# A change to a kernel

A Trainium2 kernel in Tile. Each change is traced through the code before it is run; then its result is given, and at the end why.

## The inputs

From the reference program:

~~~python
D_MODEL = 1024
BATCH = 1
SEQ = 512
DEPTH = 2
HG_HEADS = 4
HG_DIM = 64
HG_WIDTH = HG_HEADS * HG_DIM
HG_CHUNK = 64
ATT_HEADS = 4
ATT_DIM = 64
ATT_WIDTH = ATT_HEADS * ATT_DIM
IDX_HEADS = 8
IDX_DIM = 64
TOPK_MAX = 256
Q_BLOCK = 128
ROPE_THETA = 10000.0
SSM_HEADS = 8
SSM_HEADDIM = 64
SSM_WIDTH = SSM_HEADS * SSM_HEADDIM
SSM_GROUPS = 2
SSM_STATE = 128
SSM_CONV = 4
SSM_CHUNK = 128
CONV_CH = SSM_WIDTH + 2 * SSM_GROUPS * SSM_STATE
MIX_WIDTH = HG_WIDTH + ATT_WIDTH + SSM_WIDTH
IN_SPLITS = (HG_WIDTH, HG_WIDTH, HG_WIDTH, HG_WIDTH,
             ATT_WIDTH, ATT_DIM, ATT_DIM, IDX_HEADS * IDX_DIM, IDX_DIM, IDX_HEADS,
             SSM_WIDTH, CONV_CH, SSM_HEADS)
IN_WIDTH = (4 * HG_WIDTH + ATT_WIDTH + 2 * ATT_DIM + IDX_HEADS * IDX_DIM + IDX_DIM + IDX_HEADS
            + SSM_WIDTH + CONV_CH + SSM_HEADS)
D_FF = 2816
EPS = 1e-6
NEG_BIG = -1e30
kernel_name = "hybrid_hgrn2_dsa_ssd_macaron_adaln"
_drawn_inputs = setup_inputs
def setup_inputs(seed: int = 0) -> dict:
    key = jax.random.key(seed)
    ks = jax.random.split(key, 24)
    f32 = jnp.float32
    def nrm(k, shape, s):
        return jax.random.normal(k, shape, f32) * s
    x = nrm(ks[0], (BATCH, SEQ, D_MODEL), 1.0)
    c = nrm(ks[1], (BATCH, D_MODEL), 1.0)
    w_ada = nrm(ks[2], (DEPTH, D_MODEL, 9 * D_MODEL), 0.5 * D_MODEL ** -0.5)
    b_ada = nrm(ks[3], (DEPTH, 9 * D_MODEL), 0.02)
    norm_g = 1.0 + nrm(ks[4], (DEPTH, 3, D_MODEL), 0.05)
    w_ffn_gu = nrm(ks[5], (DEPTH, 2, D_MODEL, 2 * D_FF), D_MODEL ** -0.5)
    w_ffn_down = nrm(ks[6], (DEPTH, 2, D_FF, D_MODEL), D_FF ** -0.5)
    w_in = nrm(ks[7], (DEPTH, D_MODEL, IN_WIDTH), D_MODEL ** -0.5)
    w_out = nrm(ks[8], (DEPTH, MIX_WIDTH, D_MODEL), MIX_WIDTH ** -0.5)
    lb_logits = nrm(ks[9], (DEPTH, HG_WIDTH), 1.0)
    hg_norm_g = 1.0 + nrm(ks[10], (DEPTH, HG_WIDTH), 0.05)
    idx_k_norm_g = 1.0 + nrm(ks[11], (DEPTH, IDX_DIM), 0.05)
    idx_k_norm_b = nrm(ks[12], (DEPTH, IDX_DIM), 0.01)
    conv_w = nrm(ks[13], (DEPTH, SSM_CONV, CONV_CH), SSM_CONV ** -0.5)
    conv_b = nrm(ks[14], (DEPTH, CONV_CH), 0.01)
    dt0 = jnp.exp(jax.random.uniform(ks[15], (DEPTH, SSM_HEADS), f32, math.log(1e-3), math.log(1e-1)))
    dt_bias = dt0 + jnp.log(-jnp.expm1(-dt0))
    a_log = jnp.log(jax.random.uniform(ks[16], (DEPTH, SSM_HEADS), f32, 1.0, 16.0))
    d_skip = 1.0 + nrm(ks[17], (DEPTH, SSM_HEADS), 0.1)
    ssm_norm_g = 1.0 + nrm(ks[18], (DEPTH, SSM_WIDTH), 0.05)
    final_norm_g = 1.0 + nrm(ks[19], (D_MODEL,), 0.05)
    return {"x": x, "c": c, "w_ada": w_ada, "b_ada": b_ada, "norm_g": norm_g,
            "w_ffn_gu": w_ffn_gu, "w_ffn_down": w_ffn_down, "w_in": w_in, "w_out": w_out,
            "lb_logits": lb_logits, "hg_norm_g": hg_norm_g, "idx_k_norm_g": idx_k_norm_g,
            "idx_k_norm_b": idx_k_norm_b, "conv_w": conv_w, "conv_b": conv_b, "dt_bias": dt_bias,
            "a_log": a_log, "d_skip": d_skip, "ssm_norm_g": ssm_norm_g, "final_norm_g": final_norm_g}
def setup_inputs(seed=0):
    import zlib
    import numpy as np
    out = dict(_drawn_inputs(seed))
    spreads = {}
    factors = {'hg_norm_g': 7.421,
     'idx_k_norm_g': 8.0,
     'idx_k_norm_b': 8.0,
     'conv_b': 8.0,
     'd_skip': 3.173,
     'ssm_norm_g': 3.647}
    for name, (base, spread) in spreads.items():
        noise = np.random.default_rng([zlib.crc32(name.encode()), seed]).standard_normal(out[name].shape)
        drawn = base * np.exp(spread * noise) if base else spread * noise
        out[name] = __import__('jax').numpy.asarray(drawn.astype(out[name].dtype))
    for name, factor in factors.items():
        out[name] = (out[name] * factor).astype(out[name].dtype)
    return out
~~~

## The kernel

This version passes the check below. Parts that the changes do not touch are left out, as marked.

~~~python
import math
from contextlib import ExitStack
import numpy as np
import concourse.bacc as bacc
import concourse.bass as bass
import concourse.tile as tile
from concourse import mybir
from concourse.bass_utils import run_bass_kernel_spmd
F32 = mybir.dt.float32
F32R = mybir.dt.float32r
U8 = mybir.dt.uint8
AF = mybir.ActivationFunctionType
OP = mybir.AluOpType
AX = mybir.AxisListType
P = 128
D = 1024
S = 512
NF = D // P
NB = S // P
DEPTH = 2
DFF = 2816
NJ = DFF // P
EPS = 1e-6
NEG = -1e30
GONE = -3e38
TOPK = 128
IH = 8
# ... lines 28 to 37 stand in the diff
IDXLAT = 5.0
HP = 500
ORD = 'thas'
DORD = 'hiqvcCG'
HOLD = 2.5
RES = 4
EXLAT = 2.5
PTLAT = 4.5
STLAT = 10.0
DTAT = 'st'
IDXV = (1,)
LVE = 'VV'
LDG = 0
MTLAT = 12.0
KDLAT = 5.0
FP = (2,)
KT = (7, 10)
KO = (2, 3, 4, 5, 6, 7)
SLOTS = {"H": 16, "A": 14, "B": 9, "C": 18}
WBUF = 3
GF = (10, 11, 12)
NU = 18
DSPLIT = ((0, 6), (6, 11))
LEVELS = (64, 32, 16, 8, 4, 2, 1)
C_UP, C_LOW, C_NEG, C_COSF, C_SINF, C_COST, C_SINT, C_END = 0, 128, 256, 384, 896, 1408, 1536, 1664
V_BADA, V_NG, V_HGG, V_SSG, V_CW, V_CB, V_DS, V_END = 0, 72, 96, 98, 102, 134, 142, 146
R_KG, R_KB, R_DTB, R_ALOG, R_END = 0, 64, 128, 136, 144
def body(nc, tc, A):
    ctx = ExitStack()
    with ctx:
        pool = lambda name, bufs, **kw: ctx.enter_context(tc.tile_pool(name=name, bufs=bufs, **kw))
        cp = pool("consts", 1)
        wp = pool("weights", 4)
        ap = pool("acts", 1)
        sp = pool("small", 2)
        pm = pool("psmm", 2, space=bass.MemoryType.PSUM)
        pq = pool("pssm", 2, space=bass.MemoryType.PSUM)
        V, ACT, PE, GP = nc.vector, nc.scalar, nc.tensor, nc.gpsimd
        def act(tag, name, dt=F32, shape=(P, S)):
            return ap.tile(list(shape), dt, name=name, tag="act" + tag, bufs=SLOTS[tag])
        def mm(name, shape=(P, S)):
            return pm.tile(list(shape), F32, name=name, tag="mm")
        def sm(name, shape=(P, S)):
            return pq.tile(list(shape), F32, name=name, tag="sm", bufs=6)
        def pair(name):
            return [sm(name) for _ in range(2)]
        def blk(b):
            return slice(b * P, (b + 1) * P)
        with tc.high_priority(0):
            ident = cp.tile([P, P], F32, name="ident")
            nc.sync.dma_start(ident, A["ident"])
            cT = cp.tile([P, NF], F32, name="cT")
            nc.sync.dma_start(cT, A["cT"])
            vec = [cp.tile([P, V_END], F32, name=f"vec{l}") for l in range(DEPTH)]
# ... lines 92 to 100 stand in the diff
        negm = cst[:, C_NEG:C_NEG + P]
        cosF = cst[:, C_COSF:C_COSF + S]
        sinF = cst[:, C_SINF:C_SINF + S]
        cosT = cst[:, C_COST:C_COST + P].rearrange("p (b i) -> p b i", b=NB)
        sinT = cst[:, C_SINT:C_SINT + P].rearrange("p (b i) -> p b i", b=NB)
        fng = cp.tile([P, NF], F32, name="fng")
        masks = cp.tile([P, len(LEVELS), NB * 64], U8, name="masks")
        lbl = cp.tile([P, DEPTH, 2], F32, name="lbl")
        rows = [cp.tile([P, R_END], F32, name=f"rows{l}") for l in range(DEPTH)]
        def late_constants():
            nc.sync.dma_start(cst, A["cst"])
            nc.sync.dma_start(vec[1], A["vecs"][1])
            nc.sync.dma_start(fng, A["fng"])
            nc.sync.dma_start(lbl, A["lbl"])
            for l in range(DEPTH):
                nc.sync.dma_start(rows[l], A["rows"][l])
        ones = cp.tile([P, P], F32, name="ones")
        V.memset(ones, 1.0)
        mhalf = cp.tile([P, 16], F32, name="mhalf")
        V.memset(mhalf, -0.5)
        cond = cp.tile([P, NF], F32, name="cond")
        with tc.high_priority(0):
            ACT.activation(cond, cT, AF.Silu)
            crow = cp.tile([P, 2, S], F32, name="crow")
            for h in range(2):
                ps = mm("crowp")
                for k in range(4):
                    PE.transpose(ps[:, blk(k)], cond[:, 4 * h + k:4 * h + k + 1].to_broadcast([P, P]), ident)
                ACT.activation(crow[:, h], ps, AF.Copy)
        hst = [[cp.tile([P, P], F32, name=f"hst{i}{f}") for f in range(2)] for i in range(2)]
        for t in hst[0] + hst[1]:
            GP.memset(t, 0.0)
        lbs = cp.tile([P, DEPTH, 2, 2], F32, name="lbs")
# ... lines 134 to 140 stand in the diff
            V.tensor_add(t0, e0, e1)
            V.reciprocal(t0, t0)
            V.tensor_mul(e0, e0, t0)
            V.tensor_mul(e1, e1, t0)
            V.tensor_sub(lbs[:, 0, 0], e0, e0)
            V.tensor_add(t0, e0, e1)
            V.tensor_sub(lbs[:, 1, 0], t0, e0)
            for l in range(DEPTH):
                V.tensor_scalar(lbs[:, l, 1], lbs[:, l, 0], -1.0, 1.0, op0=OP.mult, op1=OP.add)
        mod = [cp.tile([P, NU, 4], F32, name=f"mod{l}") for l in range(DEPTH)]
# ... lines 151 to 189 stand in the diff
        ssq_t = {}
        def sumsq(f, h=slice(0, S), tag="C", eng=GP):
            sq = act(tag, "sq")
            ACT.activation(sq[:, h], X[f][:, h], AF.Square)
            if f == 0:
                ssq_t["t"] = sq
            else:
                (eng if f < NF - 1 else V).tensor_add(ssq_t["t"][:, h], ssq_t["t"][:, h], sq[:, h])
        def update(f, ps, gate, nxt, done, h=slice(0, S)):
            V.scalar_tensor_tensor(X[f][:, h], ps[:, h], gate, X[f][:, h], op0=OP.mult, op1=OP.add)
            if done:
                sumsq(f, h)
            if nxt:
                xsplit(*nxt, f)
        def scaled_x(f, h):
            ACT.activation(X[f][:, h], X[f][:, h], AF.Copy, scale=fng[:, f:f + 1])
        def finish(h, prb):
            rb = act("C", "rb", shape=(P, HS))
            ACT.activation(rb, prb, AF.Copy)
            for f in range(0, NF, 2):
                t = act("C", "fin", shape=(P, 2, HS))
                V.tensor_mul(t[:, 0], X[f][:, h], prb)
                if f in FP:
                    GP.tensor_mul(t[:, 1], X[f + 1][:, h], rb)
                else:
                    V.tensor_mul(t[:, 1], X[f + 1][:, h], prb)
                (nc.sync, nc.scalar)[f // 2 % 2].dma_start(A["out"][:, f:f + 2, h], t)
        def rstd(bs, tag):
            n = len(bs)
            ps = tag("msps", (P, n))
            for i, b in enumerate(bs):
                PE.matmul(ps[:, i:i + 1], ssq_t["t"][:, blk(b)], ones[:, 0:1], start=True, stop=True)
            rs = sp.tile([P, n], F32, name="rs")
            ssq_t["mean"] = V.tensor_scalar(rs, ps, 1.0 / D, EPS, op0=OP.mult, op1=OP.add).ins
            GP.tensor_tensor(rs, rs, mhalf[:, :n], op=OP.pow)
            return rs
        def spread_rows(rs, tag):
            n = rs.shape[-1]
            rb = tag("rsb", (P, n * P))
            for i in range(n):
                PE.transpose(rb[:, blk(i)], rs[:, i:i + 1].to_broadcast([P, P]), ident)
            return rb
        def first_tiles():
            hh = [act("H", "hhi", F32R) for f in range(NF)]
            hl = [act("H", "hlo", F32R) for f in range(NF)]
            return hh, hl
        ahead = []
        def xsplit(l, i, f):
            hi, lo = act("H", "xhi", F32R), act("H", "xlo", F32R)
            g = gsc[l][:, i, f:f + 1]
            ACT.activation(hi, X[f], AF.Copy, scale=g)
            V.scalar_tensor_tensor(lo, X[f], g, hi.bitcast(F32), op0=OP.mult, op1=OP.subtract)
            ahead.append((hi, lo))
        def lead(l, i, ws, ps):
            ts = []
            if LDG:
                with tc.high_priority(WAHEAD):
                    for wh, wl, raw in ws:
                        r4 = raw.rearrange("p (a b m) -> p a b m", a=4, b=2)
                        GP.tensor_tensor(r4, r4,
                                         mod[l][:, i * 6:i * 6 + 4, 1::2][:, :, :, None].to_broadcast([P, 4, 2, P]),
                                         op=OP.mult)
                        r = act("A", "shw", shape=(P, P))
                        V.tensor_reduce(r, raw.rearrange("p (q m) -> p m q", q=NF), axis=AX.X, op=OP.add)
                        ts.append(r)
            else:
                with tc.high_priority(WAHEAD):
                    for wh, wl, raw in ws:
                        t = act("A", "shw", shape=(P, P))
                        V.tensor_scalar(t, raw[:, blk(0)], shift_of(l, i, 0), None, op0=OP.mult)
                        for q in range(1, NF):
                            V.scalar_tensor_tensor(t, raw[:, blk(q)], shift_of(l, i, q), t, op0=OP.mult, op1=OP.add)
                        ts.append(t)
            pb = sm("pb", (P, 2))
            with tc.manual_schedule(engines={mybir.EngineType.PE}):
                for k, (xh, xl) in enumerate(ahead):
                    if k == KR[0]:
                        rs = rstd(range(NB), sm)
                    if k == KR[1]:
                        rb = act("C", "rb")
                        ACT.activation(rb, spread_rows(rs, sm), AF.Copy)
                    for (wh, wl, _), p in zip(ws, ps):
                        mm3(p, wh[:, blk(k)], wl[:, blk(k)], xh, xl, k == 0, k == NF - 1)
            for c, t in enumerate(ts):
                PE.matmul(pb[:, c:c + 1], t, ones[:, 0:1], start=True, stop=True)
            ahead.clear()
            sb = sp.tile([P, 2], F32, name="sb")
            V.tensor_copy(sb, pb)
            hh, hl, tt = [], [], []
            with tc.manual_schedule(engines={mybir.EngineType.DVE}):
                for f in range(NF + 1):
                    if f < NF:
                        hi, t = act("H", "hhi", F32R), act("C", "ht")
                        V.scalar_tensor_tensor(t, X[f], gsc[l][:, i, f:f + 1], rb, op0=OP.mult, op1=OP.mult)
                        ACT.activation(hi, t, AF.Identity, bias=shift_of(l, i, f))
                        hh.append(hi)
                        tt.append(t)
                    if f:
                        lo = act("H", "hlo", F32R)
                        V.scalar_tensor_tensor(lo, tt[f - 1], shift_of(l, i, f - 1), hh[f - 1].bitcast(F32),
                                               op0=OP.add, op1=OP.subtract)
                        hl.append(lo)
            return hh, hl, sb, rb
        def weights(src, n, keep=False, eng=None):
            with tc.high_priority(max(0, min(WAHEAD, tc.cur_priority - floor[0]))):
                raw = wp.tile([P, n], F32, name="wraw", tag="wraw")
                nc.sync.dma_start(raw, src)
                hi = wp.tile([P, n], F32R, name="whi", tag="whi", bufs=WBUF)
                lo = wp.tile([P, n], F32R, name="wlo", tag="wlo", bufs=WBUF)
                ACT.activation(hi, raw, AF.Copy)
                (eng or V).tensor_sub(lo, raw, hi.bitcast(F32))
            return (hi, lo, raw) if keep else (hi, lo)
        clk = [0.0]
        def tick(us):
            clk[0] += us
        def weave(dense, chains):
            when = lambda e: e[0]() if callable(e[0]) else e[0]
            src, todo = [0.0, dense], [[0.0, g] for g in chains]
            while src or todo:
                live = todo + ([src] if src else [])
                e = next((e for e in live if when(e) <= clk[0]), None)
                if e is None:
                    e = min(live, key=when)
                    assert when(e) < math.inf
                    clk[0] = when(e)
                r = next(e[1], e)
                if r is not e:
                    e[0] = r if callable(r) else clk[0] + (r or 0.0)
                elif e is src:
                    src = None
                else:
                    todo.remove(e)
        def mm3(ps, wh, wl, xh, xl, first, last):
            tick(0.681)
            PE.matmul(ps, wh, xh, start=first, stop=False)
            PE.matmul(ps, wh, xl, start=False, stop=False)
# ... lines 326 to 398 stand in the diff
                        pg, pu = mm("pg"), sm("pu")
                        with tc.issue_after(floor[1]):
                            wg, wu = [weights(A["wgu"][l, w, j, g], 1024) for g in range(2)]
                        for (wh, wl), ps in ((wg, pg), (wu, pu)):
# ... lines 403 to 414 stand in the diff
                    hi = act("A", "ahi", F32R)
                    if jj % 2 == 0:
                        lo2 = act("B", "alo", F32R, (P, 2, S))
# ... lines 418 to 426 stand in the diff
                for f in range(NF):
                    pd = mm("pd")
                    ws = [weights(A["wdn"][l, w, hf, f, :, j0 * P:j1 * P], (j1 - j0) * P) for j0, j1 in DSPLIT]
                    def down(h, j0, j1):
                        for j in range(j0, j1):
                            g = j >= DSPLIT[1][0]
                            wh, wl = ws[g]
                            c = blk(j - DSPLIT[g][0])
                            mm3(pd[:, h], wh[:, c], wl[:, c], ah[j][:, h], al[j][:, h], j == 0, j == n - 1)
                    gate = gate_of(l, i, f)
                    if hf == 0 or nxt or f < NF - 1:
                        down(slice(0, S), 0, n)
                        update(f, pd, gate, nxt if hf else None, hf)
                        if hf and nxt is None:
                            scaled_x(f, slice(0, S))
                    else:
                        with tc.manual_schedule(engines={mybir.EngineType.PE}):
                            down(half(0), 0, n)
                            update(f, pd, gate, None, hf, half(0))
                            scaled_x(f, half(0))
                            pd = mm("pd")
                            down(half(1), 0, KT[0])
                            rs = rstd((0, 1), sm)
                            down(half(1), KT[0], KT[1])
                            prb = spread_rows(rs, sm)
                            down(half(1), KT[1], n)
                            update(f, pd, gate, None, hf, half(1))
                            rs = rstd((2, 3), sm)
                            scaled_x(f, half(1))
                            with tc.issue_after(ssq_t["mean"]):
                                finish(half(0), prb)
                            finish(half(1), spread_rows(rs, sm))
                    next(side, None)
# ... lines 460 to 463 left out
        def mixer(l, nxt):
            iqp = pair("pq")
            hh, hl, sb, rb = lead(l, 1, [weights(A["winF"][l, 2 + c], 1024, True) for c in range(2)], iqp)
            with tc.manual_schedule(engines={mybir.EngineType.PE}):
                mixer_woven(l, nxt, iqp, hh, hl, sb, rb)
        def mixer_woven(l, nxt, iqp, hh, hl, sb, rb):
            vc, rw = vec[l], rows[l]
            at = {}
# ... lines 472 to 474 left out
            def mark(k, lat):
                at[k] = clk[0] + lat
            def need(*ks):
                return lambda: max(at.get(k, math.inf) for k in ks)
# ... lines 479 to 482 left out
            def fm(c):
                wh, wl = weights(A["winF"][l, c], 1024, eng=GP if c in GF else None)
                ps = mm("pf")
                for k in range(NF):
                    mm3(ps, wh[:, blk(k)], wl[:, blk(k)], hh[k], hl[k], k == 0, k == NF - 1)
                    yield
                return ps
            def tm_group(name, n, kc, evac):
                ws = [weights(A[name][l, q], kc * n) for q in range(NF // kc)]
                for bp in range(2):
                    pp = mm("pt", (P, 2, n))
                    for kk in range(NF):
                        wh, wl = ws[kk // kc]
                        k = kk % kc
                        wk = slice(k * n, (k + 1) * n)
                        for u in range(2):
                            b = 2 * bp + u
                            o = pp[:, u]
                            first = kk == 0 and u == 0
                            last = kk == NF - 1 and u == 1
                            g = dict(skip_group_check=True)
                            PE.matmul(o, hh[kk][:, blk(b)], wh[:, wk], start=first, stop=False, **g)
                            PE.matmul(o, hl[kk][:, blk(b)], wh[:, wk], start=False, stop=False, **g)
                            PE.matmul(o, hh[kk][:, blk(b)], wl[:, wk], start=False, stop=last, **g)
# ... lines 507 to 509 left out
            def rope_fm(ps, c=None, tag="A"):
                raw = act(tag, "rraw")
                if c is None:
                    ACT.activation(raw, ps, AF.Copy)
                else:
                    tc.keep_in_program_order(V.tensor_mul(raw, ps, rb))
                    ACT.activation(raw, raw, AF.Identity, bias=sb[:, c:c + 1])
                o = act(tag, "rope")
                for q in range(4):
                    d = q ^ 1
                    nc.scalar.dma_start(o[32 * q:32 * q + 32], raw[32 * d:32 * d + 32])
                V.tensor_tensor(o, o, sinF, op=OP.mult)
                GP.tensor_tensor(raw, raw, cosF, op=OP.mult)
                V.tensor_add(o, o, raw)
                return o
            kv = sp.tile([P, NB, 208], F32, name="kv", bufs=1)
            ak, av, ik, iw, dtr = (kv[:, :, c0:c1] for c0, c1 in ((0, 64), (64, 128), (128, 192), (192, 200), (200, 208)))
            iqr, aqr, kr_ = [], [], []
            def keys():
                V.tensor_scalar(iw, iw, IH ** -0.5 * 64 ** -0.5, None, op0=OP.mult)
                mean = sp.tile([P, NB], F32, name="lnm")
                V.tensor_reduce(mean, ik, axis=AX.X, op=OP.add)
                V.tensor_scalar(mean, mean, 1.0 / 64, None, op0=OP.mult)
                V.tensor_tensor(ik, ik, bc(mean, NB, 64), op=OP.subtract)
                lsq = act("A", "lsq", shape=(P, NB, 64))
                ACT.activation(lsq, ik, AF.Square)
                var = sp.tile([P, NB], F32, name="lnv")
                V.tensor_reduce(var, lsq, axis=AX.X, op=OP.add)
                V.tensor_scalar(var, var, 1.0 / 64, EPS, op0=OP.mult, op1=OP.add)
                GP.tensor_tensor(var, var, mhalf[:, :NB], op=OP.pow)
                V.tensor_tensor(ik, ik, bc(var, NB, 64), op=OP.mult)
                V.tensor_tensor(ik, ik, rw[:, None, R_KG:R_KG + 64].to_broadcast([P, NB, 64]), op=OP.mult)
                V.tensor_tensor(ik, ik, rw[:, None, R_KB:R_KB + 64].to_broadcast([P, NB, 64]), op=OP.add)
                t1 = sp.tile([P, NB, 32], F32, name="rt1")
                for src in (ik, ak):
                    kr = act("A", "kr", shape=(P, NB, 2, 64))
                    x1, x2 = src[:, :, 0:32], src[:, :, 32:64]
                    o1, o2 = kr[:, :, 0, 0:32], kr[:, :, 0, 32:64]
                    V.tensor_tensor(t1, x2, sinT, op=OP.mult)
                    V.tensor_tensor(o1, x1, cosT, op=OP.mult)
                    V.tensor_tensor(o1, o1, t1, op=OP.subtract)
                    V.tensor_tensor(t1, x1, sinT, op=OP.mult)
                    V.tensor_tensor(o2, x2, cosT, op=OP.mult)
                    V.tensor_tensor(o2, o2, t1, op=OP.add)
                    ACT.activation(kr[:, :, 1], kr[:, :, 0], AF.Copy)
                    kr_.append(kr)
# ... lines 556 to 560 left out
            def d_forget():
                kf.append(act("B", "kf", shape=(P, 2, S)))
                lf.append(act("B", "lf", shape=(P, 2, S)))
                for f in range(2):
# ... lines 565 to 567 left out
                    ACT.activation(k_, ps, AF.Sigmoid, scale=-1.0)
                    ub = lbs[:, l, 1, f:f + 1]
                    V.tensor_scalar(l_, l_, ub, lbs[:, l, 0, f:f + 1], op0=OP.mult, op1=OP.add)
# ... lines 571 to 600 left out
            def d_conv():
                for f in range(NF):
                    ps = yield from fm(10 + f)
                    raw, t = act("C", "xraw"), act("C", "xbc")
# ... lines 605 to 637 left out
            def topk():
# ... lines 639 to 652 left out
                last = [0.0]
# ... lines 654 to 683 left out
            def select():
                for j in range(1, NB):
# ... lines 686 to 689 left out
                    for r in range(TOPK // 8):
                        first = V.max(m8, acc[:, :n])
# ... lines 692 to 709 left out
            def hgrn():
# ... lines 711 to 743 left out
                ready = clk[0] + 6.0
                for li, m in enumerate(LEVELS):
                    xl = cur
# ... lines 747 to 762 left out
                    ready = nready
# ... lines 764 to 786 left out
                last = clk[0] + KDLAT
                for b in range(NB):
                    yield need_pair(last)
                    last = clk[0] + STLAT
# ... lines 791 to 825 left out
                    sq = sp.tile([P, 4, 64], F32, name="hsq")
# ... lines 827 to 834 left out
            def attends():
# ... lines 836 to 838 left out
                for j in range(NB):
# ... lines 840 to 842 left out
                    bias = negm if j == 0 else selb[j][:, :n]
# ... lines 844 to 899 left out
            def ssd():
# ... lines 901 to 942 left out
                def decays(b):
# ... lines 944 to 974 left out
                    for g in range(2):
                        mt = mts[:, g]
                        for r in range(4):
# ... lines 978 to 981 left out
                            else:
                                ACT.activation(mt[:, r], pr[g][:, blk(r)], AF.Relu, scale=-1.0,
                                               bias=acs[:, b, h:h + 1])
# ... lines 985 to 987 left out
                def outputs(b, prev, xdt, bt, mts, ready):
# ... lines 989 to 1018 left out
                    for g in range(2):
                        sq = sp.tile([P, 256], F32, name="ssq", bufs=1)
# ... lines 1021 to 1053 left out
            def ysplit(f0, tag):
# ... lines 1055 to 1060 left out
                for f in (f0, f0 + 1):
                    ps = pp[f - f0]
                    if tag == "B":
                        t = act("B", "yhl", F32R, (P, 2, S))
                        hi, lo = t[:, 0], t[:, 1]
                    else:
                        hi, lo = act(tag, "yhi", F32R), act(tag, "ylo", F32R)
# ... lines 1068 to 1076 left out
            def halves(name):
# ... lines 1078 to 1083 left out
            def project(ks, tile, load, nxt, last):
                for f in range(NF):
                    if not last and f == RES:
                        yield need("tail")
                    wh, wl, off = load(f)
# ... lines 1089 to 1115 left out
        spread = lambda us: [v for u in us for v in (0, u)]
# ... lines 1117 to 1152 left out
def lay_out(x, c, w_ada, b_ada, norm_g, w_ffn_gu, w_ffn_down, w_in, w_out, lb_logits, hg_norm_g,
            idx_k_norm_g, idx_k_norm_b, conv_w, conv_b, dt_bias, a_log, d_skip, ssm_norm_g, final_norm_g):
    C = np.ascontiguousarray
    fm = lambda v: v.reshape(-1, P).T
    I = {}
# ... lines 1158 to 1167 left out
    vecs, rows = [], []
# ... lines 1169 to 1182 left out
    hq, hf, hi, hg, aq, ak, av, iq, ik, iw, sz, sxbc, sdt = np.split(
# ... lines 1184 to 1202 left out
def build(I):
    nc = bacc.Bacc("TRN2", target_bir_lowering=False, num_devices=1,
                   dynamic_dma_scratch_size=2048)
    A = {k: nc.dram_tensor(k, v.shape, mybir.dt.from_np(v.dtype), kind="ExternalInput").ap() for k, v in I.items()}
    A["out"] = nc.dram_tensor("out", (P, NF, S), F32, kind="ExternalOutput").ap()
# ... lines 1208 to 1213 left out
    I = lay_out(**{k: np.asarray(v) for k, v in inputs.items()})
# ... lines 1215 to 1218 left out
~~~

## The check

Each version is built for the chip and then run in the instruction-level simulator with its race detector on. The run must end, and the outputs must be finite and agree with the reference within bounds. A version can fail by a data race, a semaphore race, a deadlock, NaN or inf, wrong values, a read of memory that it has not written, or a refusal by the build. The simulator fills memory that was never written with NaN and refuses most reads of bytes that still belong to an earlier tile. Tile gives a tile its slot at its first write; tiles of one tag take their slots in the order in which the code first writes them, while other ready work may be reordered; a deadlock over slots is found when the kernel is built.

## Change 1, to the kernel above

~~~diff
--- before.py
+++ after.py
@@ -28,10 +28,16 @@
 AH = 4
 SH = 8
 WAHEAD = 3000
-SEQ = "xwxwxwxxxxx"
-WE = (1, 0, 0, 1)
+EV = "s0 x0 w0 w1 s1 x1 w2 s2 x2 w3 s3 x3 w4 s4 x4 x5 s5 x6 x7 s6 s7 h0 w5 h1 w6 h2 w7 h3 h4 h5 h6 h7"
+BYTES = {"s": 0.52, "h": 0.52, "x": 0.26, "w": 0.52}
+RATE = 0.39
+DMA0 = 4.6
 KR = (4, 5)
 NA = 8
+AW = "BwwBwwB"
+RT = (2.0, 4.0)
+SQL = 1.5
+MANUAL = ("PE", "DVE", "Activation", "SP")
 SPACE = 1.6
 LEVLAT = 6.0
 ATTLAT = 6.5
@@ -92,9 +98,7 @@
             nc.sync.dma_start(vec[0], A["vecs"][0])
             X = []
             for f in range(NF):
-                t = cp.tile([P, S], F32, name=f"x{f}")
-                nc.sync.dma_start(t, A["xT"][:, f, :])
-                X.append(t)
+                X.append(cp.tile([P, S], F32, name=f"x{f}"))
         cst = cp.tile([P, C_END], F32, name="cst")
         upm = cst[:, C_UP:C_UP + P]
         lowm = cst[:, C_LOW:C_LOW + P]
@@ -134,7 +138,7 @@
         def lower_bounds():
             w = cp.tile([P, 4, 2], F32, name="lbw")
             e0, e1, t0 = w[:, 0], w[:, 1], w[:, 2]
-            V.tensor_tensor(t0, lbl[:, 0], lbl[:, 1], op=OP.max)
+            tc.keep_in_program_order(V.tensor_tensor(t0, lbl[:, 0], lbl[:, 1], op=OP.max))
             V.tensor_tensor(e0, lbl[:, 0], t0, op=OP.subtract)
             V.tensor_tensor(e1, lbl[:, 1], t0, op=OP.subtract)
             ACT.activation(w[:, 0:2], w[:, 0:2], AF.Exp)
@@ -151,39 +155,29 @@
         gsc = [cp.tile([P, 3, NF], F32, name=f"gsc{l}") for l in range(DEPTH)]
         gate_of = lambda l, i, f: mod[l][:, i * 6 + 4 + f // 4, f % 4:f % 4 + 1]
         shift_of = lambda l, i, f: mod[l][:, i * 6 + f // 2, 2 * (f % 2) + 1:2 * (f % 2) + 2]
-        def ada(l, u, first=False):
+        def ada(l, u):
             part = sp.tile([P, 4, 2], F32, name="adap", bufs=3)
             for q in range(8):
                 c, h = divmod(q, 2)
                 raw = act("C", "adaw")
-                dma = nc.sync.dma_start(raw, A["wada"][l, u, q]).ins
-                if first:
-                    floor[1] = dma
+                nc.sync.dma_start(raw, A["wada"][l, u, q])
                 V.scalar_tensor_tensor(raw, raw, 1.0, crow[:, h], op0=OP.mult, op1=OP.mult,
                                        accum_out=part[:, c, h:h + 1])
-                if first and q % 4 == 3:
-                    ada_fin(l, u, part, (c - 1, c + 1))
-                    yield
-            if not first:
-                ada_fin(l, u, part, (0, 4))
-        def ada_fin(l, u, part, cs):
-            c0, c1 = cs
-            m = mod[l][:, u, c0:c1]
-            V.tensor_add(m, part[:, c0:c1, 0], part[:, c0:c1, 1])
-            V.tensor_add(m, m, vec[l][:, V_BADA + 4 * u + c0:V_BADA + 4 * u + c1])
+            m = mod[l][:, u, :]
+            V.tensor_add(m, part[:, :, 0], part[:, :, 1])
+            V.tensor_add(m, m, vec[l][:, V_BADA + 4 * u:V_BADA + 4 * u + 4])
             i, r = divmod(u, 6)
             if r < 4:
-                f0, f1 = 2 * r + c0 // 2, 2 * r + c1 // 2
+                f0, f1 = 2 * r, 2 * r + 2
                 o = V_NG + i * NF
-                V.scalar_tensor_tensor(gsc[l][:, i, f0:f1], mod[l][:, u, c0:c1:2], 1.0,
+                V.scalar_tensor_tensor(gsc[l][:, i, f0:f1], mod[l][:, u, 0:4:2], 1.0,
                                        vec[l][:, o + f0:o + f1], op0=OP.add, op1=OP.mult)
             elif i != 1:
                 V.tensor_scalar(m, m, 0.5, None, op0=OP.mult)
         def ada_side(items):
             for it in items:
                 if it:
-                    for _ in ada(*it):
-                        pass
+                    ada(*it)
                 yield
         HS = S // 2
         half = lambda th: slice(th * HS, (th + 1) * HS)
@@ -326,73 +320,232 @@
             PE.matmul(ps, wl, xh, start=False, stop=last)
         floor = [0, None]
         def begin(pre):
-            with tc.high_priority(0):
-                for f in range(NF):
-                    sumsq(f, tag="A", eng=V)
-                rs = rstd(range(NB), mm)
-                rb = act("A", "rb")
-                ACT.activation(rb, spread_rows(rs, mm), AF.Copy)
-                hh, hl = first_tiles()
-                W = {}
-                def product(k, j):
+            first = {}
+            with tc.high_priority(0), tc.manual_schedule(engines=set(getattr(mybir.EngineType, e) for e in MANUAL)):
+                part = cp.tile([P, NF, 2], F32, name="part0")
+                b1 = cp.tile([P, 4, 2], F32, name="bada1")
+                V.tensor_scalar(b1, vec[0][:, V_BADA:V_BADA + 16].rearrange("p (u c) -> p u c", u=4)[:, :, 0::2],
+                                1.0, None, op0=OP.add)
+                tiles = [(0, 0), (0, 1), (1, 0), (1, 1), (2, 0), (2, 1), (3, 0), (3, 1)]
+                NL = 5
+                bank = [sm("pgu") for _ in range(6)]
+                bank += [None, None]
+                ss = mm("ssq")
+                W, XK, HK, raws, here, g_ok = {}, {}, {}, {}, set(), set()
+                av, todo, pend, cnt = {}, [], [], [0] * 8
+                t = dict(dve=5.0, dma=DMA0, pe=7.0)
+                nada = [0]
+                def dve(us, at=0.0):
+                    t["dve"] = max(t["dve"], at) + us
+                    return t["dve"]
+                def flush(keep=()):
+                    for f in pend[:]:
+                        pend.remove(f)
+                        f()
+                def product(n, k):
+                    if bank[n] is None:
+                        bank[n] = mm("pgu")
+                    wh, wl = W[n]
+                    xh, xl = (XK if n < NL else HK)[k]
                     b = blk(k % 4)
-                    for (wh, wl), ps in zip(W[j], pre[j]):
-                        mm3(ps, wh[k // 4][:, b], wl[k // 4][:, b], hh[k], hl[k], k == 0, k == NF - 1)
-                units = [ada(0, u, True) for u in range(4)]
-                k = 0
-                for step in SEQ:
-                    if step == "x":
-                        next(units[k // 2], None)
-                        t = act("A", "ht")
-                        GP.tensor_mul(t, X[k], rb)
-                        g = dict(scale=gsc[0][:, 0, k:k + 1], bias=shift_of(0, 0, k))
-                        ACT.activation(hh[k], t, AF.Identity, **g)
-                        ACT.activation(t, t, AF.Identity, **g)
-                        V.tensor_sub(hl[k], t, hh[k].bitcast(F32))
-                        for j in W:
-                            product(k, j)
-                        k += 1
+                    mm3(bank[n], wh[k // 4][:, b], wl[k // 4][:, b], xh, xl, cnt[n] == 0, cnt[n] == NF - 1)
+                    cnt[n] += 1
+                def pump(until):
+                    while todo and t["pe"] < until:
+                        c = [e for e in todo if e[0] <= until and (rbv or e[1] != 1)]
+                        if not c:
+                            break
+                        e = min(c, key=lambda e: e[1:3])
+                        todo.remove(e)
+                        t["pe"] = max(t["pe"], e[0]) + e[3]
+                        e[4]()
+                def ready(n, k):
+                    if n in W and k in (XK if n < NL else HK):
+                        at = max(av[("w", n)], av[("x" if n < NL else "h", k)]) + 0.15
+                        todo.append((at, 2 if n < NL else 1, (k, n), 0.681, lambda: product(n, k)))
+                def got_w(n):
+                    for k in range(NF):
+                        ready(n, k)
+                def got_x(k):
+                    for n in range(NL):
+                        ready(n, k)
+                def got_h(k):
+                    for n in range(NL, 8):
+                        ready(n, k)
+                def square(k):
+                    sq = act("A", "sq")
+                    ACT.activation(sq, X[k], AF.Square)
+                    def go():
+                        PE.matmul(ss, ones, sq, start=k == 0, stop=k == NF - 1)
+                        if k == NF - 1:
+                            root()
+                    todo.append((t["dma"] + SQL, 0, (k, 0), 0.87, go))
+                rbv = []
+                def root():
+                    rows_ = act("A", "rows")
+                    ACT.activation(rows_, ss, AF.Copy)
+                    def turn():
+                        ms = mm("msps")
+                        for b in range(NB):
+                            PE.transpose(ms[:, blk(b)], rows_[:, blk(b)], ident)
+                        rs = sp.tile([P, NB], F32, name="rs")
+                        V.tensor_scalar(rs, ms[:, 0::P], 1.0 / D, EPS, op0=OP.mult, op1=OP.add)
+                        GP.tensor_tensor(rs, rs, mhalf[:, :NB], op=OP.pow)
+                        def spread():
+                            rb = act("C", "rb")
+                            ACT.activation(rb, spread_rows(rs, mm), AF.Copy)
+                            rbv.append(rb)
+                        todo.append((t["pe"] + RT[1], 0, (9, 0), 0.44, spread))
+                    todo.append((t["pe"] + RT[0], 0, (8, 0), 0.44, turn))
+                def split_x(k):
+                    tag = "H" if k < 6 else "C"
+                    hi, lo = act(tag, "xhi", F32R), act(tag, "xlo", F32R)
+                    g = gsc[0][:, 0, k:k + 1]
+                    ACT.activation(hi, X[k], AF.Copy, scale=g)
+                    def low():
+                        V.scalar_tensor_tensor(lo, X[k], g, hi.bitcast(F32), op0=OP.mult, op1=OP.subtract)
+                        av[("x", k)] = dve(0.745)
+                        XK[k] = (hi, lo)
+                        got_x(k)
+                    pend.append(low)
+                def ada_chunk(k, h):
+                    n = nada[0]
+                    nada[0] += 1
+                    if AW[n % len(AW)] == "w":
+                        raw = wp.tile([P, 1024], F32, name="adaw", tag="wraw")
                     else:
-                        j = len(W)
-                        if j < 2:
-                            pre[j] = mm("pg"), sm("pu")
-                        else:
-                            t = pair("pgu")
-                            pre[j] = tuple(t)
-                        W[j] = [first_weights(A["wgu"][0, 0, j, g], WE[j], j > 1) for g in range(2)]
-                        for q in range(k):
-                            product(q, j)
+                        raw = act("B", "adaw", F32, (P, 2, S)).rearrange("p q s -> p (q s)")
+                    c = 2 * (k % 2) + h
+                    floor[1] = nc.sync.dma_start(raw.rearrange("p (q s) -> p q s", q=2),
+                                                 A["wada"][0, k // 2, 2 * c:2 * c + 2].rearrange("q p s -> p q s")).ins
+                    V.scalar_tensor_tensor(raw, raw, 1.0, crow.rearrange("p q s -> p (q s)"), op0=OP.mult, op1=OP.mult,
+                                           accum_out=part[:, k, h:h + 1])
+                    dve(1.22, t["dma"])
+                def weight(n):
+                    j, g = tiles[n]
+                    src = A["wgu"][0, 0, j, g]
+                    if n < NL:
+                        raw = [act("C", "fraw") for _ in range(2)]
+                        for q in range(2):
+                            nc.sync.dma_start(raw[q], src[:, q * S:(q + 1) * S])
+                        raws[n] = raw
+                    else:
+                        r = wp.tile([P, 1024], F32, name="wraw", tag="wraw")
+                        nc.sync.dma_start(r, src)
+                        raw = [r[:, :S], r[:, S:]]
+                    if n <= NL:
+                        hi = [act("A", "fw", F32R) for _ in range(2)]
+                        l2 = act("B", "fw", F32R, (P, 2, S))
+                        lo = [l2[:, 0], l2[:, 1]]
+                    else:
+                        a = wp.tile([P, 1024], F32R, name="whi", tag="whi", bufs=WBUF)
+                        b = wp.tile([P, 1024], F32R, name="wlo", tag="wlo", bufs=WBUF)
+                        hi, lo = [[v[:, :S], v[:, S:]] for v in (a, b)]
+                    for q in range(2):
+                        ACT.activation(hi[q], raw[q], AF.Copy)
+                    def low():
+                        for q in range(2):
+                            V.tensor_sub(lo[q], raw[q], hi[q].bitcast(F32))
+                        W[n] = (hi, lo)
+                        av[("w", n)] = dve(1.4)
+                        got_w(n)
+                    pend.append(low)
+                def shift_x(n):
+                    for e in sorted((e for e in todo if e[1] == 2 and e[2][0] <= n - 2), key=lambda e: e[2]):
+                        todo.remove(e)
+                        t["pe"] = max(t["pe"], e[0]) + e[3]
+                        e[4]()
+                    ht = act("C", "ht")
+                    V.scalar_tensor_tensor(ht, X[n], gsc[0][:, 0, n:n + 1], rbv[0], op0=OP.mult, op1=OP.mult)
+                    dve(0.745)
+                    flush()
+                    hi, lo = act("H", "hhi", F32R), act("H", "hlo", F32R)
+                    ACT.activation(hi, ht, AF.Identity, bias=shift_of(0, 0, n))
+                    hh.append(hi)
+                    hl.append(lo)
+                    def low():
+                        V.scalar_tensor_tensor(lo, ht, shift_of(0, 0, n), hi.bitcast(F32), op0=OP.add, op1=OP.subtract)
+                        av[("h", n)] = dve(0.745)
+                        HK[n] = (hi, lo)
+                        got_h(n)
+                    pend.append(low)
+                hh, hl, wait_h = [], [], []
+                for e in EV.split():
+                    kind, n = e[0], int(e[1])
+                    t["dma"] += BYTES[kind] / RATE
+                    if kind == "x":
+                        nc.sync.dma_start(X[n], A["xT"][:, n, :])
+                        square(n)
+                        flush()
+                    elif kind == "w":
+                        weight(n)
+                        last = pend.pop()
+                        flush()
+                        pend.append(last)
+                    elif kind == "s":
+                        ada_chunk(n, 0)
+                        V.scalar_tensor_tensor(gsc[0][:, 0, n:n + 1], part[:, n, 0:1], b1[:, n // 2, n % 2:n % 2 + 1],
+                                               vec[0][:, V_NG + n:V_NG + n + 1], op0=OP.add, op1=OP.mult)
+                        dve(0.15)
+                        flush()
+                        g_ok.add(n)
+                    else:
+                        ada_chunk(n, 1)
+                        o = V_BADA + 4 * (n // 2) + 2 * (n % 2) + 1
+                        V.tensor_add(shift_of(0, 0, n), part[:, n, 1:2], vec[0][:, o:o + 1])
+                        dve(0.15)
+                        flush()
+                        wait_h.append(n)
+                    while rbv and wait_h:
+                        shift_x(wait_h.pop(0))
+                    if kind == "x":
+                        here.add(n)
+                    if kind in "xs" and n in g_ok and n in here:
+                        split_x(n)
+                    pump(t["dve"])
+                while wait_h:
+                    pump(t["dve"] + 0.5) if rbv else pump(t["pe"] + 1.0)
+                    if rbv:
+                        shift_x(wait_h.pop(0))
+                flush()
+                pump(1e9)
+            for n, (j, g) in enumerate(tiles):
+                pre.setdefault(j, []).append(bank[n])
+                if n < NL:
+                    first.setdefault(j, []).append(raws[n])
             floor[0] = tc.cur_priority
-            return hh, hl
-        def first_weights(src, eng, big):
-            raw = wp.tile([P, 1024], F32, name="wraw", tag="wraw")
-            nc.sync.dma_start(raw, src)
-            hi, lo = [], []
-            if big:
-                h = wp.tile([P, 1024], F32R, name="whi", tag="whi", bufs=WBUF)
-                t = wp.tile([P, 1024], F32R, name="wlo", tag="wlo", bufs=WBUF)
-                hi, lo = [[v[:, :512], v[:, 512:]] for v in (h, t)]
-            else:
-                t = act("B", "fw", F32R, (P, 2, S))
-                hi, lo = [act("A", "fw", F32R) for _ in range(2)], [t[:, 0], t[:, 1]]
-            for q in range(2):
-                c = slice(q * 512, (q + 1) * 512)
-                ACT.activation(hi[q], raw[:, c], AF.Copy)
-                (V if eng else GP).tensor_sub(lo[q], raw[:, c], hi[q].bitcast(F32))
-            return hi, lo
+            return hh, hl, rbv[0], first
+        def shifts(l, i, halves):
+            ts = []
+            for raw in halves:
+                t = act("A", "shw", shape=(P, P))
+                V.tensor_scalar(t, raw[0][:, blk(0)], shift_of(l, i, 0), None, op0=OP.mult)
+                for q in range(1, NF):
+                    V.scalar_tensor_tensor(t, raw[q // 4][:, blk(q % 4)], shift_of(l, i, q), t, op0=OP.mult, op1=OP.add)
+                ts.append(t)
+            pb = mm("pb", (P, 2))
+            for c, t in enumerate(ts):
+                PE.matmul(pb[:, c:c + 1], t, ones[:, 0:1], start=True, stop=True)
+            sb = sp.tile([P, 2], F32, name="sb")
+            V.tensor_copy(sb[:, :len(ts)], pb[:, :len(ts)])
+            return sb
         def ffn(l, w, side, nxt):
             i = 2 * w
             n = NJ // 2
             pre = {}
+            seq = [list(range(n)), list(range(n, 2 * n))]
             if l == 0 and i == 0:
-                hh, hl = begin(pre)
+                hh, hl, rb, first = begin(pre)
+                seq[0] = [3, 0, 4, 1, 5, 2, 6, 7, 8, 9, 10]
             else:
+                first = {}
                 pre[0] = mm("pg"), sm("pu")
                 hh, hl, sb, rb = lead(l, i, [weights(A["wgu"][l, w, 0, g], 1024, True) for g in range(2)], pre[0])
             for hf in range(2):
-                ah, al = [], []
-                for jj in range(n):
-                    j = hf * n + jj
+                ah, al = {}, {}
+                for jj, j in enumerate(seq[hf]):
+                    if j in first:
+                        sb = shifts(l, i, first[j])
                     if j in pre:
                         pg, pu = pre[j]
                     else:
@@ -403,12 +556,15 @@
                             for k in range(NF):
                                 mm3(ps, wh[:, blk(k)], wl[:, blk(k)], hh[k], hl[k], k == 0, k == NF - 1)
                     a = act("C", "a")
-                    if j == 0 and (l or i):
-                        u = act("C", "u")
+                    if j in first or j == 0:
                         V.tensor_mul(a, pg, rb)
-                        V.tensor_mul(u, pu, rb)
                         ACT.activation(a, a, AF.Silu, bias=sb[:, 0:1])
-                        V.scalar_tensor_tensor(a, u, sb[:, 1:2], a, op0=OP.add, op1=OP.mult)
+                        if j in first and len(first[j]) == 1:
+                            V.tensor_mul(a, a, pu)
+                        else:
+                            u = act("C", "u")
+                            V.tensor_mul(u, pu, rb)
+                            V.scalar_tensor_tensor(a, u, sb[:, 1:2], a, op0=OP.add, op1=OP.mult)
                     else:
                         ACT.activation(a, pg, AF.Silu)
                         V.tensor_mul(a, a, pu)
@@ -418,9 +574,9 @@
                     lo = lo2[:, jj % 2]
                     ACT.activation(hi, a, AF.Copy)
                     V.tensor_sub(lo, a, hi.bitcast(F32))
-                    ah.append(hi)
-                    al.append(lo)
-                    if l == 0 and i == 0 and j == 0:
+                    ah[j - hf * n] = hi
+                    al[j - hf * n] = lo
+                    if l == 0 and i == 0 and j == 5:
                         with tc.issue_after(floor[1]):
                             late_constants()
                     next(side, None)
~~~

### Trace

1. The diff, in order.
 - Constants: `SEQ` and `WE` go; `EV`, `BYTES`, `RATE`, `DMA0`, `AW`, `RT`, `SQL` and `MANUAL` arrive.
 - The x loads move into `begin`.
 - One op of `lower_bounds` is pinned in order.
 - `ada` loses its `first` path.
 - `begin` is rewritten: PSUM tags mm and sm; tags A, B, C, H, wraw, whi, wlo; new `part0` and `bada1`.
 - `shifts` is new: an mm bank, `shw` in A, `sb`.
 - `ffn` takes an order `seq`, uses dicts `ah` and `al`, and issues `late_constants` at j == 5.

2. Modulation values. Does each gsc and shift get the right columns?
 - `ada_chunk(k, h)` has c = 2*(k%2)+h and loads `A["wada"][0, k // 2, 2 * c:2 * c + 2]`. These are the two q halves that the old `divmod(q, 2)` paired with `crow[:, 0]` and `crow[:, 1]`. `accum_out=part[:, k, h:h+1]` sums all 1024 products.
 - For k=0, h=0: u=0, c=0. For k=7, h=1: u=3, c=3, q 6..7.
 - `b1[u, c]` is 1 + bias at even columns. gsc is therefore (part + 1 + bias)*norm, as the old form gave.
 - The shift goes to `mod[0][:, n//2, 2(n%2)+1]` with bias column 4u+2(n%2)+1.
 - Even columns of units 0 to 3 are no longer written. Printed readers of those units use `shift_of`, which is odd, and the `LDG` branch also takes `1::2`. Values agree.

3. The reciprocal root.
 - `PE.matmul(ss, ones, sq, ...)` puts the token sums on every partition.
 - The transposes of `rows_` give ms[i, 128b+j] = sum of token 128b+i, and `ms[:, 0::P]` picks four columns. That is the layout `spread_rows` expects.
 - Start is at k=0 and stop at k=7. Availability rises with k, so the emission order is 0..7, and `root()` follows the last.

4. Are product counts exact?
 - `ready(n, k)` appends only when both operands exist, from whichever came second, so each pair enters once.
 - `cnt[n]` runs 0..7, giving start on the first and stop on the last, whatever k order is used.
 - Each bank holds one group only, so the `first_mm` clearing described on the Trainium skill's PSUM page cannot hit another open group.

5. PSUM slots.
 - sm has 6 buffers and banks 0..5 take all six. `rstd` is not called here, and `spread_rows(rs, mm)` uses mm.
 - mm has 2: ss, ms, rsb, then banks 6 and 7. Does a bank get in front of rsb? Banks 6 and 7 need `HK`, which needs `rbv`, set after the spread. Closed.
 - After `begin`, both mm slots are held by j=3. `seq[0] = [3, 0, 4, ...]` drains j=3 first, before `pb = mm("pb", ...)` of j=0. Had j=0 led, its pb would have waited on later evacuations.
 - j=4 takes an mm and an sm; j=0 has by then freed banks 0 and 1.

6. Tag H, 16 slots, under program order on PE, DVE and Activation.
 - x0..x5 take 12, and h0, h1 take 4. h_n needs n-1 x pairs released, k = 0..n-2.
 - `shift_x(n)` first emits every waiting x product with `e[2][0] <= n - 2`, before writing h_n. At n=2 that is k=0; at n=7 it is k ≤ 5, all six pairs.
 - Are those products in todo already? W[0..4] are set when w4's low is flushed in s4, and all x splits are flushed by h0. Yes.
 - `hlo` of n is written at the following flush, after that emission too.

7. Tag A, 14 slots.
 - Before w5 there are 10 fw tiles, leaving 4 for `sq` and `rows`.
 - Running the clock: s0 ends dma 5.93 and dve 7.30. sq0 is available at 8.1 and emitted in w1's pump (dve 9.45).
 - sq1 at 12.77 is emitted in x1's pump (13.37); sq2 at 16.1 in x2's pump (16.9).
 - sq3 at 19.43 comes out by w4's pump. sq4 and sq5 are out by about x5 or s5, sq6 and sq7 by about s6.
 - At most two or three are live. Each matmul is emitted behind only products whose operands are already emitted, so no cycle forms.
 - w5 adds 2: 12 fw plus rows is 13.
 - Later, 11 `ahi` plus 2 `shw` is 13, with fw released by the final `pump(1e9)`.

8. Tag C, 18 slots: 10 fraw held until `shifts`, 4 for x6 and x7, 1 rb, leaving 3. Two `ht` overlap, since `shift_x(n+1)` writes its ht before flushing low(n). Fits. In `ffn`, x6 and x7 are free; fraw, rb, a, u and rotating adaw fit.

9. Tags B and wraw: can a chunk's DVE op precede the low that frees its slot?
 - Chunk DVE goes before `flush()` on DVE, so this is the dangerous shape.
 - B, 9 slots: at most 6 `fw` plus adaws whose readers are earlier on DVE, so a slot is always free.
 - wraw, 4 slots: at most one pending low holds a raw at any chunk (w5 at h1, w7 at h3). Free slots remain.
 - whi and wlo: n=6 and 7 use two of three.

10. Does the Python loop end?
 - `pump(t["pe"] + 1.0)` could spin if the only task lies 2 µs ahead and rbv is empty.
 - sq7 is emitted near 27 to 28, the turn follows about 2 µs later, and the spread about 4 after that. dve passes 31 at h0 and grows over 1 µs with each later h event. rbv is set within the event list, so `pump(t["pe"] + 1.0)` never runs.

11. `ffn` use.
 - `first` is {0: two raws, 1: two, 2: one}. j=2: gate n=4 ran on XK, so it is multiplied by rb and biased; up n=5 ran on HK, so `V.tensor_mul(a, a, pu)` is right. j=3 ran wholly on HK and takes the plain branch.
 - `sb[:, :len(ts)]` is written exactly where it is read. `raw[q // 4][:, blk(q % 4)]` covers k=0..7.
 - `ah[j - hf * n]` restores the index for `down`. The `lo2` pairs go by jj, so each half is written once.
 - Other calls have `first = {}` and reach the branch by j == 0 with lead's sb and rb.
 - Each DVE op has one PSUM input at most.

12. `late_constants` now runs at position 4 (0-based) of `seq[0]`, after four `next(side)`. Would a side item read vec[1] or lbl before that? The call sites are left out, so this stays open. The printed need of `gate_of(0, 0, f)` in this same ffn suggests layer 0 units first, which read vec[0]. Whether hidden lines name `SEQ` or `WE` cannot be seen either.

13. Weighing. No printed line yields a fault. The riskiest new access is h_n entering H slots of live x tiles under fixed engine order; it is closed by the loop in `shift_x` over `e[2][0] <= n - 2`. Next is mm reuse by `pb`, closed by j=3 leading `seq[0]`. What remains is a slot cycle missed by hand timing, or a hidden reader of the late constants. The forecast is a pass.

Verdict before the run: it passes the check (chance of passing: 82 in 100).

### Result

The version passed the check.

## Why change 1 passed

A near version deadlocked:

~~~text
DeadlockException: Deadlock detected!
Tile whi_683 (needed by I-685, InstActivation from kernel.py::293) is waiting for a slot of tag 'whi' (without tag= or offset=, a tile's tag is its name) of pool 'weights' (bufs=3); all of that tag's slots are held by whi_379, whi_433, whi_677.
Tile hhi_507 (needed by I-509, InstActivation from kernel.py::459) is waiting for a slot of tag 'actH' of pool 'acts' (bufs=16); all of that tag's slots are held by hhi_387, hhi_393, hhi_418, hhi_449, hhi_463, hhi_488, hlo_388, hlo_394, hlo_419, hlo_450, hlo_464, hlo_489, xhi_287, xhi_299, xlo_288, xlo_300.
[cut]
~~~

From that version to this one:

~~~diff
--- before.py
+++ after.py
@@ -452,4 +452,8 @@
                     pend.append(low)
                 def shift_x(n):
+                    for e in sorted((e for e in todo if e[1] == 2 and e[2][0] <= n - 2), key=lambda e: e[2]):
+                        todo.remove(e)
+                        t["pe"] = max(t["pe"], e[0]) + e[3]
+                        e[4]()
                     ht = act("C", "ht")
                     V.scalar_tensor_tensor(ht, X[n], gsc[0][:, 0, n:n + 1], rbv[0], op0=OP.mult, op1=OP.mult)
~~~

Tag H is where this could most easily have broken. `SLOTS` gives it 16 slots. The x pairs 0 to 5 take 12 and the h pairs 0 and 1 take 4, so from n = 2 on the h pair of `n` can be written only once n-1 of those x pairs are released. `MANUAL` fixes the order on PE, and `pump` picks by `e[1:3]`: h products carry 1 and x products carry 2. An x product can therefore be emitted behind products of an h tile that is itself waiting for that x slot.

The lines that prevent this are the loop at the head of `shift_x`: it emits every waiting product with `e[1] == 2 and e[2][0] <= n - 2` before the new h tiles are written.

The near version lacks only that loop. In its message, `hhi_507` waits while six `hhi`, six `hlo`, two `xhi` and two `xlo` hold all 16 slots. So it is the seventh h tile, n = 6, and two x pairs are still held. The message does not print the PE products that hold them; likely they are x products queued behind products that need h tile 6. The wait of `whi_683` is likely a consequence: `whi_379` and `whi_433` are likely weights 6 and 7, whose products need the missing h tiles.

The slot rule comes from the code and the message.

On a chip. No chip run of this version is shown, and a pass in the simulator leaves that open.

The trace in hindsight. Step 6 decided it: it counted 12 plus 4 slots, derived that n-1 x pairs must be released, and closed the risk with the loop in `shift_x`, the very lines the near version lacks. It did not spell out that `pump` ranks h products ahead of x products, which is why the loop is needed. The pass settles, for the checker, the open doubts of step 12 about hidden readers of the late constants and hidden uses of `SEQ` or `WE`; that step rested on left-out lines. It also settles the remaining worry of step 13 about a slot cycle missed by hand timing.

To carry over. When a hand-ordered schedule puts tiles of two kinds in one tag, count how many old tiles each new one must displace, and check that the last readers of those are emitted on the in-order engine before anything that needs the new tile.
